# A change to a kernel

A Trainium2 kernel in raw Bass. Each change is traced through the code before it is run; then its result is given, and at the end why.

## The inputs

From the reference program:

~~~python
D_MODEL = 1024
BATCH = 1
SEQ = 256
DEPTH = 2
N_HEADS = 16
QK_NOPE_DIM = 64
QK_ROPE_DIM = 32
QK_DIM = QK_NOPE_DIM + QK_ROPE_DIM
V_HEAD_DIM = 64
Q_LORA_RANK = 384
KV_LORA_RANK = 256
ROPE_THETA = 10000.0
Q_BLOCK = 128
HYENA_WIDTH = 1024
HYENA_ORDER = 2
SHORT_CONV_WIDTH = 3
FILTER_EMB_DIM = 33
FILTER_HIDDEN = 64
DECAY_TARGET = 1e-2
FAST_DECAY_PCT = 0.3
SLOW_DECAY_PCT = 1.5
N_EXPERTS = 16
EC_CAPACITY_FACTOR = 2
EXPERT_FF = 1408
N_BRANCHES = 2
RMS_EPS = 1e-6
COL_Q = 0
COL_KV = COL_Q + Q_LORA_RANK
COL_KROPE = COL_KV + KV_LORA_RANK
COL_HYENA = COL_KROPE + QK_ROPE_DIM
COL_GATE = COL_HYENA + (HYENA_ORDER + 1) * HYENA_WIDTH
IN_COLS = COL_GATE + N_BRANCHES * D_MODEL
kernel_name = "hybrid_mla_hyena_ec_moe_encoder"
~~~

The reference program's inputs, by name, type and shape:

~~~text
x: float32 [1, 256, 1024]
norm1_w: float32 [2, 1024]
w_in: float32 [2, 1024, 5792]
q_a_norm_w: float32 [2, 384]
w_q_b: float32 [2, 384, 1536]
kv_a_norm_w: float32 [2, 256]
w_kv_b: float32 [2, 256, 2048]
q_norm_w: float32 [2, 96]
k_norm_w: float32 [2, 96]
short_conv_w: float32 [2, 3, 3072]
short_conv_b: float32 [2, 3072]
filt_w1: float32 [2, 33, 64]
filt_b1: float32 [2, 64]
filt_freq1: float32 [2, 64]
filt_w2: float32 [2, 64, 64]
filt_b2: float32 [2, 64]
filt_freq2: float32 [2, 64]
filt_w3: float32 [2, 64, 2048]
filt_skip: float32 [2, 2, 1024]
w_attn_branch: float32 [2, 1024, 1024]
w_hyena_branch: float32 [2, 1024, 1024]
w_out: float32 [2, 1024, 1024]
norm2_w: float32 [2, 1024]
router_w: float32 [2, 1024, 16]
expert_w_gate: float32 [2, 16, 1024, 1408]
expert_w_up: float32 [2, 16, 1024, 1408]
expert_w_down: float32 [2, 16, 1408, 1024]
~~~

## The kernel

This version passes the check below. Parts that the changes do not touch are left out, as marked.

~~~python
from contextlib import ExitStack
import concourse.bass as bass
from concourse import mybir
F32 = mybir.dt.float32
ALU = mybir.AluOpType
ACT = mybir.ActivationFunctionType
AX = mybir.AxisListType
ds = bass.ds
P = 128
D, S, DEPTH = 1024, 256, 2
SB, DB = S // P, D // P
NH, NOPE, ROPE, VD = 16, 64, 32, 64
# ... lines 13 to 91 left out
EP = 32
W_N = DB + DB * EP
def build(nc, x, vecs, fvecs, qkw_in, consts_in, decay_in, w_lat, w_q_b, units_in,
          filt12, filt3, filt3_next, w_ga, w_gbu, w_down, w_down_last, out):
    with ExitStack() as ctx:
# ... lines 97 to 114 left out
        ps_t = ctx.enter_context(nc.psum_tensor("ps", [P, 8, 512], F32))
        def bank(b, n=512, off=0, rows=P, row0=0):
            return ps_t[row0:row0 + rows, b, off:off + n]
# ... lines 118 to 154 left out
        mT = uT_t[:, 2048:4096].rearrange("p (i s) -> p i s", s=S)
# ... lines 156 to 223 left out
        tok_sum_dve w_sum_pool wout_psum xmid_dve n2_dve norm2_rms xn2_act xn2T_psum xn2T_dve xn2T_act lgT_psum lgT_dve lg_psum lmax_dve lexp_act
# ... lines 225 to 235 left out
        def _(sp):
            for L in range(DEPTH):
# ... lines 238 to 336 left out
                sp.wait_ge(s["lgT_psum"], (L + 1) * SB)
# ... lines 338 to 425 left out
        def _(pe):
            mm = nc.tensor.matmul
# ... lines 428 to 432 left out
            def unread(count):
                for _ in range(count):
                    mm(bank(7, S), late[:, 0:P], late[:, 0:S], start=True, stop=True)
            def filter_hidden(L, k):
                if k == 0:
                    pe.wait_ge(s["dft_in"], 16)
                    pe.wait_ge(s["filt_in"], 16 * (L + 1))
                    mm(bank(7, S), w12[L][0:33, 0:P], cst[0:33, C_FEAT:C_FEAT + S],
                       start=True, stop=True).then_inc(s["filt_psum"], 1)
                else:
                    pe.wait_ge(s["consts_in"], 16)
                    pe.wait_ge(s["sin_act"], 2 * L + 1)
                    mm(bank(7, S), w12[L][:, 64:64 + P], h1T[L], start=True, stop=True).then_inc(s["filt_psum"], 1)
            def filter_time(L, it):
# ... lines 447 to 452 left out
                for t in range(SB):
# ... lines 454 to 459 left out
                    m = mm(bank(t), h, w, start=True, stop=True)
# ... lines 461 to 464 left out
            def filter_spectrum(L, it, f, bank0):
# ... lines 466 to 468 left out
                for par in range(2):
                    m = mm(bank(bank0 + par, rows=NK), basis(par, f), hflt[L][it % 2][:, par], start=True, stop=True)
                m.then_inc(s["dft_psum"], 1)
            def filter_sum(L, it, b, off):
# ... lines 473 to 475 left out
                for j in range(4):
                    m = mm(bank(b, 1, off + j), habs[L][:, j * P:(j + 1) * P], ones, start=True, stop=True)
# ... lines 478 to 502 left out
            for L in range(DEPTH):
# ... lines 504 to 517 left out
                for t in range(SB):
                    for i in range(DB):
# ... lines 520 to 523 left out
                        mm(bank(4 + 2 * t, QR + ROPE), xw[:, i, t * P:(t + 1) * P], m1[:, i, 0:QR + ROPE],
                           start=i == 0, stop=i == DB - 1)
                    for i in range(DB):
                        m = mm(bank(5 + 2 * t, KVR), xw[:, i, t * P:(t + 1) * P], m1[:, i, QR + ROPE:LAT],
                               start=i == 0, stop=i == DB - 1)
                    if t == 0:
                        pe.wait_ge(s["r_dve"], L + 1)
                        for tt_ in range(SB):
                            m = mm(bank(2, P, tt_ * P), n1[:, tt_:tt_ + 1].to_broadcast([P, P]), ident, start=True, stop=True)
# ... lines 533 to 547 left out
                def half_block(b, k):
                    n, j = 1 + b // 4, b % 4
                    for i in range(4 * k, 4 * k + 4):
                        m = mm(bank(b % 2, S), unit8(L, n)[:, i, j * P:(j + 1) * P], xnT[:, i],
# ... lines 552 to 567 left out
                for g in range(6):
# ... lines 569 to 571 left out
                    for i in range(QB):
                        m = mm(bank((3 + g) % 7), latT[:, i, t * P:(t + 1) * P], m2[L][:, i, c * 512:(c + 1) * 512],
# ... lines 574 to 579 left out
                for g in range(8):
# ... lines 581 to 585 left out
                    for i in range(KVB):
                        m = mm(bank((3 + g % 6) % 7), latT[:, QB + i, t * P:(t + 1) * P], wkv[:, i, c * 512:(c + 1) * 512],
# ... lines 588 to 599 left out
                def gate_product(i, g, dst):
                    for k in range(DB):
                        m = mm(dst, unit8(L, 7 + 2 * (i // 4) + g)[:, k, i % 4 * P:(i % 4 + 1) * P], xnT[:, k],
# ... lines 603 to 611 left out
                def scores(G):
# ... lines 613 to 615 left out
                    for t in range(SB):
                        for hd in range(HEADS):
                            k = slice(NOPE * (hd % 2), NOPE * (hd % 2 + 1))
                            mm(bank(3 + hd, S, t * S), qkT[k, hd // 2, t * P:(t + 1) * P], qkT[k, hd // 2, S:2 * S],
                               start=t == 0, stop=False)
                    for t in range(SB):
                        for hd in range(HEADS):
                            k = slice(ROPE * hd, ROPE * (hd + 1))
                            m = mm(bank(3 + hd, S, t * S), qkT[k, 2, t * P:(t + 1) * P], qkT[k, 2, S:2 * S],
# ... lines 625 to 632 left out
                def values(G, pair):
# ... lines 634 to 637 left out
                    for kb in range(SB):
                        for hd in range(2):
                            m = mm(bank(7, S, rows=VD, row0=VD * hd), v_t[:, kb, (2 * g + hd) * VD:(2 * g + hd + 1) * VD],
# ... lines 641 to 686 left out
                def to_spectrum(it):
# ... lines 688 to 694 left out
                    for f in range(2):
                        for par in range(2):
                            m = mm(bank(2 * f + par, rows=NK), basis(par, f), z_t[:, c, par], start=True, stop=True)
                        m.then_inc(s["zf_psum"], 1)
                def from_spectrum(it):
# ... lines 700 to 702 left out
                    for j in range(4):
                        for par in range(2):
                            for f in range(2):
                                a = C_IF + (2 * par + f) * P
                                m = mm(bank(5 + j // 2, P, (j % 2) * S + par * P), yf[:, 2 * par + f, j * P:(j + 1) * P],
# ... lines 708 to 710 left out
                def branch(i, g):
                    c, j = i // 4, i % 4
                    n = 11 + 2 * c + g
                    if j == 0:
                        unit_arrived(L, n)
                    if i < 2 and g == 0:
                        pe.wait_ge(s["b_dve"], (L + 1) * 8)
                    elif i < 2:
                        pe.wait_ge(s["post_dve"], (L + 1) * 4 + FREE)
                    elif g == 0:
                        pe.wait_ge(s["merged_dve"], L * 8 + i - 1)
                    for k in range(DB):
                        m = mm(bank(2 * (i % 2) + 1, S, g * S), unit8(L, n)[:, k, j * P:(j + 1) * P],
                               (uT if g else aT)[:, k], start=k == 0, stop=k == DB - 1)
                    if g == 1:
                        m.then_inc(s["branch_psum"], 1)
                def own_filter(it):
                    if it < 3:
                        filter_time(0, it + 1)
                    for f in range(2):
                        filter_spectrum(0, it, f, 3 + 2 * f)
                    if it == 0:
                        pe.wait_ge(s["sig_act"], 1)
                    filter_sum(0, it, 2, 0)
                if L == 0:
                    filter_time(0, 0)
                    next_gates()
                    for it in range(3):
                        own_filter(it)
                    z_transposed(0)
                    for f in range(2):
                        filter_spectrum(0, 3, f, 3 + 2 * f)
                    z_transposed(1)
                    filter_sum(0, 3, 2, 0)
                else:
                    z_transposed(0)
                    next_gates()
                    z_transposed(1)
                next_gates()
                to_spectrum(0)
                next_gates()
                next_gates()
                to_spectrum(1)
                next_gates()
                from_spectrum(0)
                next_gates()
                z_transposed(2)
                next_gates()
                to_spectrum(2)
                next_gates()
                from_spectrum(1)
                next_gates()
                z_transposed(3)
                next_gates()
                to_spectrum(3)
                next_gates()
                from_spectrum(2)
                next_gates()
                branch(0, 0)
                next_gates()
                next_gates()
                from_spectrum(3)
                branch(1, 0)
                branch(0, 1)
                branch(1, 1)
                for i in range(2, DB):
                    branch(i, 0)
                    branch(i, 1)
                def product(b, rows, cols, k0=0, k1=4):
                    for k in range(k0, k1):
                        m = mm(bank(b), rows[:, k], cols[:, k * HW:(k + 1) * HW],
                               start=k == 0, stop=k == 3)
                    if k1 == 4:
                        m.then_inc(s["wout_psum"], 1)
                def rows_of(a, half, t):
                    return a[:, 4 * half:4 * half + 4, t * P:(t + 1) * P]
                def w_rows(n, half):
                    return unit(L, n)[:, 4 * HW * half:4 * HW * (half + 1)]
                def w_sum_ready(k):
                    pe.wait_ge(s["w_sum_pool"], L * 4 + k)
                def tok_sum_ready(k):
                    pe.wait_ge(s["tok_sum_dve"], L * 4 + k)
                def added(k):
# ... lines 794 to 813 stand in the diff
                       start=True, stop=True).then_inc(s["lg_psum"], 1)
                unit_arrived(L, 16)
                unit_arrived(L, 15)
                pe.wait_ge(s["sig_act"], (L + 1) * 8)
                pe.wait_ge(s["merged_dve"], L * 8 + 4)
                product(7, rows_of(mT, 0, 0), w_rows(16, 0))
                pe.wait_ge(s["merged_dve"], (L + 1) * 8)
                product(5, rows_of(mT, 1, 0), w_rows(16, 1))
                tok_sum_ready(1)
                w_sum_ready(1)
                product(6, rows_of(aT, 0, 0), wsum[0])
                tok_sum_ready(2)
                w_sum_ready(2)
                product(4, rows_of(aT, 1, 0), wsum[1])
                tok_sum_ready(3)
                added(4)
                product(7, rows_of(aT, 1, 1), w_rows(15, 1))
                pe.wait_ge(s["consts_in"], 16)
                x_transposed(0, 1)
                tok_sum_ready(4)
                w_sum_ready(3)
                added(5)
                product(5, rows_of(aT, 0, 1), w_rows(15, 0))
                x_transposed(0, 0)
# ... lines 838 to 851 stand in the diff
                    return mm(bank(4 + k), ident, x3[:, t, c * HW:(c + 1) * HW], start=True, stop=False)
                held(0)
                pe.wait_ge(s["aff_dve"], (L + 1) * SB)
                for t in range(SB):
                    m = tp(bank(0, P, t * P, rows=E), aff[:, t], ident)
                m.then_inc(s["affT_psum"], 1)
                pe.wait_ge(s["consts_in"], 16)
                for k in range(1, 4):
                    m = held(k)
                m.then_inc(s["x_held_psum"], 1)
                pe.wait_ge(s["left_dve"], L + 1)
                for t in range(SB):
                    m = tp(bank(1, E, t * E), work[:, t * P:(t + 1) * P], ident[0:E, 0:E])
                m.then_inc(s["leftT_psum"], 1)
                pe.wait_ge(s["dft_in"], 16)
                pe.wait_ge(s["picked_dve"], L + 1)
                tri = cst[:, C_TRI:C_TRI + P]
                mm(bank(0, SB * E, S), tri, picked, start=True, stop=False)
                mm(bank(0, E, S + E), ones.to_broadcast([P, P]), picked[:, 0:E], start=False,
                   stop=True).then_inc(s["rank_psum"], 1)
                def group(g, last):
                    pe.wait_ge(s["pick_dve"], L * NG + g + 1)
                    pe.wait_ge(s["xn2_act"], (L + 1) * SB)
                    pe.wait_ge(s["o_act"], L * E + g * GROUP + FREE)
                    pe.wait_ge(s["o_dve"], L * E + g * GROUP + FREE)
                    def picked_rows(b):
                        if b >= 2:
                            pe.wait_ge(s["xs_dve"], 4 * (L * NG + g) + b - 1 + FREE)
                        for i in (2 * b, 2 * b + 1):
                            for t in range(SB):
                                m = mm(bank(b % 2, P, (i % 2) * P), xn2[:, t, i * P:(i + 1) * P], pick[:, t],
                                       start=t == 0, stop=t == SB - 1)
                        m.then_inc(s["xs_psum"], 1)
                    picked_rows(0)
                    picked_rows(1)
                    if g:
                        picked_rows(2)
                        picked_rows(3)
                    for q in range(GROUP):
                        e = g * GROUP + q
                        n = L * E + e
                        def product(b, w, i):
                            for j in range(CT):
                                row, c0 = w[i], j * FT
                                if b == 3 and e == 1 and i >= DB - 2 and (i == DB - 1 or j >= 2):
                                    row, c0 = xt, (i - 1) * FF - HELD_AT + j * FT
                                elif b == 3 and e == 1 and i == DB - 3 and j < 3 and L == DEPTH - 1:
                                    row, c0 = cst, C_F + j * FT
                                m = mm(bank(b, QW[j], rows=CAP, row0=CAP * j), xs[:, i, q * CAP:(q + 1) * CAP],
                                       row[:, c0:c0 + QW[j]], start=i == 0, stop=i == DB - 1)
                            return m
                        home = int(second_home(L, e))
                        if home == 0:
                            pe.wait_ge(wga_in[0], L * 8 * E + 8 * e + 32)
                        elif L < DEPTH - 1 and e >= E - 2:
                            pe.wait_ge(wga_in[1], 8 * E + 16 * (e - E) + 96)
                        else:
                            pe.wait_ge(wga_in[1], L * (8 * E + 80) + 8 * (e - 1) + 80)
                        ahead = FILTER_STEPS[q]
                        if q == 2:
                            pe.wait_ge(s["wga_third_in"], 48 * (L + 1))
                        if L == DEPTH - 1 and last and q == GROUP - 1:
                            pe.wait_ge(s["wga_last_in"], 16)
                        pe.wait_ge(s["sil_act"], n + FREE)
                        for i in range(DB):
                            if e == 0 and i == 4:
                                picked_rows(2)
                                picked_rows(3)
                            if q == 0 and i % 2 == 0:
                                pe.wait_ge(s["xs_dve"], 4 * (L * NG + g) + i // 2 + 1 + FREE)
                            m = product(2, wg[home], i)
                            if e == 0 and i in (0, 3, 5):
                                m.then_inc(s["gate_rows"], 1)
                        m.then_inc(s["gate_done"], 1)
                        if last and L < DEPTH - 1 and ahead[0] is not None:
                            filter_ahead(L + 1, ahead[0], n)
                        pe.wait_ge(s["hid_dve"], n + FREE)
                        product(3, wu[home], 0).then_inc(s["gate_a"], 1)
                        pe.wait_ge(s["wgbu_in"], 16 * (L * E + 1 + e))
                        for i in range(1, DB):
# ... lines 932 to 937 left out
                            m = product(3, wu[home], i)
# ... lines 939 to 965 left out
                        for b in range(FB):
                            for c in range(2):
                                for j in range(len(TILES[b])):
                                    m = mm(bank(c, rows=CAP, row0=CAP * j),
# ... lines 970 to 983 left out
                def to_tokens(n, k, t, c):
                    if n - L * E < HELD:
                        mm(bank(4 + k), gselT[:, t * P:(t + 1) * P], o_sb[:, c * 512:(c + 1) * 512],
# ... lines 987 to 989 left out
                    mm(bank(6 + k % 2), gselT[:, t * P:(t + 1) * P], o_sb[:, c * 512:(c + 1) * 512],
                       start=True, stop=True).then_inc(s["y2_psum"], 1)
                def last_output(n):
                    def tiles(c, r0, r1):
                        for r in range(r0, r1):
                            b, j = r // CT, r % CT
                            m = mm(bank(5 - c % 2, QC, rows=CAP, row0=CAP * j), hT[:, b * P + CAP * j:b * P + CAP * (j + 1)],
# ... lines 997 to 999 left out
                    def quarter_to_tokens(c):
                        pe.wait_ge(s["x_dve"], n * 4 + max(c - 1, 0) + X_FREE)
                        for t in range(SB):
                            m = mm(bank(6 + c % 2, QC, t * QC), gselT[:, t * P:(t + 1) * P], o_sb[:, c * QC:(c + 1) * QC],
# ... lines 1004 to 1039 left out
        def _(act):
# ... lines 1041 to 1054 left out
            for L in range(DEPTH):
# ... lines 1056 to 1099 left out
                def odd_filter(M, it, banks):
                    n, c = it // 2, it % 2
                    for f in range(2):
                        act.wait_ge(s["dft_psum"], M * 8 + 2 * it + f + 1)
                        af(spec[M][0:NK, n, 2 + f, c * HW:(c + 1) * HW], bank(banks[f] + 1, rows=NK),
# ... lines 1105 to 1184 left out
                def odd_z(it):
                    if it >= 1:
                        act.wait_ge(s["prod_dve"], L * 4 + it)
                    for f in range(2):
                        act.wait_ge(s["zf_psum"], L * 8 + 2 * it + f + 1)
                        af(ab[:, 2 + f], bank(2 * f + 1, rows=NK), ACT.Copy).then_inc(s["odd_act"], 1)
# ... lines 1191 to 1223 left out
                def scaled_copies(t, b):
                    act.wait_ge(s["xn2T_psum"], L * 8 + 4 * t + (b + 2 * (1 - t)) % 4 + 1)
                    for i in (2 * b, 2 * b + 1):
                        m = af(aT[:, i, t * P:(t + 1) * P], bank(b, P, (i % 2) * S + t * P), ACT.Copy,
                               scale=fvec[:, W_N2 + i:W_N2 + i + 1])
                    m.then_inc(s["xn2T_act"], 1)
# ... lines 1230 to 1238 left out
                scaled_copies(0, 3)
                scaled_copies(0, 1)
# ... lines 1241 to 1243 left out
                scaled_copies(1, 1)
                squares(1, 1)
                root(1)
                scaled_copies(1, 3)
# ... lines 1248 to 1260 left out
                def expert(e, last, ahead=(), held=False):
# ... lines 1262 to 1265 left out
                    af(sil[0:ROWS_LAST, 2 * P:FT], bank(2, P, 2 * P, rows=ROWS_LAST),
# ... lines 1267 to 1304 left out
        def _(dve):
# ... lines 1306 to 1316 left out
            def sine_argument(L, k):
# ... lines 1318 to 1320 left out
                ts(a, bank(7, S, rows=64), vec[0:64, c:c + 1], vec[0:64, c + 1:c + 2], ALU.add, ALU.mult)
# ... lines 1322 to 1343 left out
            def filter_parts(L, it, banks, sums):
                n, c = it // 2, it % 2
                cs = slice(c * HW, (c + 1) * HW)
                for f in range(2):
                    dve.wait_ge(s["hodd_act"], L * 8 + 2 * it + f + 1)
                    even, odd = bank(banks[f], rows=NK), spec[L][0:NK, n, 2 + f, cs]
# ... lines 1350 to 1380 left out
            for L in range(DEPTH):
# ... lines 1382 to 1528 left out
                def sums(it):
                    dve.drain()
                    for f in range(2):
                        dve.wait_ge(s["odd_act"], L * 8 + 2 * it + f + 1)
                        even, odd = bank(2 * f, rows=NK), ab[:, 2 + f]
# ... lines 1534 to 1567 left out
                        for r in range(2):
                            k = n * DB + b0 + r
                            m = stt(uT[:, b0 + r], uT[:, b0 + r], hinv[:, k:k + 1], uT[:, 8 * (n + 1) + b0 + r],
                                    ALU.mult, ALU.mult)
                    m.then_inc(s["post_dve"], 1)
                sums(0)
                products(0)
                spectrum(0)
                sums(1)
                gate_z(0)
                products(1)
                spectrum(1)
                sums(2)
                gate_z(1)
                products(2)
                spectrum(2)
                sums(3)
                products(3)
                gate_z(2)
                spectrum(3)
                gate_z(3)
                for i in range(DB):
                    dve.wait_ge(s["sig_act"], L * 8 + i + 1)
                    dve.wait_ge(s["branch_psum"], L * 8 + i + 1)
                    gm = gm_t[:, i % 2]
                    tt(gm, sg[i], bank(2 * (i % 2) + 1), ALU.mult)
                    dve.drain()
                    tt(mT[:, i], gm[:, 0:S], gm[:, S:2 * S], ALU.add).then_inc(s["merged_dve"], 1)
                def rows_of(a, half, t):
                    return a[:, 4 * half:4 * half + 4, t * P:(t + 1) * P]
                def token_sum(out, a, b, op):
                    tt(out, a, b, op).then_inc(s["tok_sum_dve"], 1)
                def x_add(t, c, b, products):
                    dve.wait_ge(s["wout_psum"], L * 7 + products)
                    xc = x3[:, t, c * 512:(c + 1) * 512]
                    tt(xc, xc, bank(b), ALU.add).then_inc(s["xmid_dve"], 1)
                def scaled_copies(t, b):
                    dve.wait_ge(s["xn2T_psum"], L * 8 + 4 * t + (b + 2 * (1 - t)) % 4 + 1)
                    for i in (2 * b, 2 * b + 1):
                        m = ts(aT[:, i, t * P:(t + 1) * P], bank(b, P, (i % 2) * S + t * P),
                               fvec[:, W_N2 + i:W_N2 + i + 1], None, ALU.mult)
                    m.then_inc(s["xn2T_dve"], 1)
                def logits_by_k(t):
                    dve.wait_ge(s["lgT_psum"], L * SB + t + 1)
                    copy(lgT[:, t * P:(t + 1) * P], bank(4, P, t * P)).then_inc(s["lgT_dve"], 1)
                def inverse_norm(t):
                    dve.wait_ge(s["norm2_rms"], L * SB + t + 1)
                    recip(n2[:, t:t + 1], n2[:, 2 + t:3 + t]).then_inc(s["n2_dve"], 1)
                def largest(t):
                    dve.wait_ge(s["lg_psum"], L * SB + t + 1)
                    reduce(lmax[:, t:t + 1], bank(5 + t, E, t * E), AX.X, ALU.max, negate=True)
                    dve.drain()
                    tt(lmax[:, t:t + 1], lmax[:, t:t + 1], n2[:, t:t + 1], ALU.mult).then_inc(s["lmax_dve"], 1)
                def affinities(t):
                    dve.wait_ge(s["lexp_act"], L * SB + t + 1)
                    recip(lmax[:, 2 + t:3 + t], lmax[:, 2 + t:3 + t])
                    dve.drain()
                    ts(aff[:, t], aff[:, t], lmax[:, 2 + t:3 + t], None, ALU.mult).then_inc(s["aff_dve"], 1)
                dve.drain()
                token_sum(rows_of(aT, 0, 0), rows_of(mT, 0, 1), rows_of(mT, 1, 1), ALU.add)
                dve.drain()
                token_sum(rows_of(aT, 1, 0), rows_of(aT, 0, 0), rows_of(mT, 0, 0), ALU.subtract)
                for t, c in ((0, 1), (0, 0), (1, 0), (1, 1)):
                    x_add(t, c, 7, 1)
                dve.drain()
                token_sum(rows_of(aT, 1, 1), rows_of(mT, 1, 0), rows_of(aT, 1, 0), ALU.subtract)
                token_sum(rows_of(aT, 0, 1), rows_of(mT, 0, 0), rows_of(mT, 0, 1), ALU.subtract)
                dve.drain()
                x_add(0, 1, 5, 2)
                x_add(0, 0, 6, 3)
                x_add(1, 0, 6, 3)
                dve.drain()
                for t, c in ((0, 0), (1, 0), (1, 1)):
                    x_add(t, c, 4, 4)
                dve.drain()
                x_add(0, 0, 7, 5)
                dve.wait_ge(s["fvec_in"], 16 * (L + 1))
                scaled_copies(0, 2)
                dve.drain()
                x_add(1, 0, 5, 6)
# ... lines 1648 to 1659 stand in the diff
                affinities(0)
                affinities(1)
                dve.wait_ge(s["affT_psum"], L + 1)
                left = bank(0, S, rows=E)
                for _ in range(CAP // 8):
                    nc.vector.max(top8, left)
                    dve.drain()
                    m = nc.vector.match_replace(work, top8, left, -1.0)
                    dve.drain()
                    left = work
                m.then_inc(s["left_dve"], 1)
                dve.wait_ge(s["leftT_psum"], L + 1)
                ts(picked, bank(1, SB * E), 0.0, None, ALU.is_lt).then_inc(s["picked_dve"], 1)
                dve.wait_ge(s["rank_psum"], L + 1)
                dve.drain()
                tt(pos_flat, picked, bank(0, SB * E, S), ALU.mult)
                dve.drain()
                def group(g, last, first=False):
                    for t in range(SB):
                        m = tt(pick[:, t].rearrange("p (q c) -> p q c", q=GROUP),
                               cst[:, C_IOTA:C_IOTA + P].rearrange("p (q c) -> p q c", q=GROUP),
                               pos[:, t, ds(g * GROUP, GROUP)].unsqueeze(2).to_broadcast([P, GROUP, CAP]),
                               ALU.is_equal)
                    m.then_inc(s["pick_dve"], 1)
                    for b in range(4):
                        dve.wait_ge(s["xs_psum"], 4 * (L * NG + g) + b + 1)
                        tt(xs[:, 2 * b:2 * b + 2], bank(b % 2, S).rearrange("p (i c) -> p i c", i=2),
                               fvec[:, W_N2 + 2 * b:W_N2 + 2 * b + 2].unsqueeze(2).to_broadcast([P, 2, P]),
                               ALU.mult).then_inc(s["xs_dve"], 1)
                    for q in range(GROUP):
                        e = g * GROUP + q
                        n = L * E + e
                        for t in range(SB):
                            m = ts(gsel[:, t], cst[:, C_IOTA:C_IOTA + P], pos[:, t, ds(e, 1)],
                                   aff[:, t, ds(e, 1)], ALU.is_equal, ALU.mult)
                        m.then_inc(s["gsel_dve"], 1)
                        if last and L < DEPTH - 1 and FILTER_STEPS[q][0] is not None:
                            filter_ahead(L + 1, FILTER_STEPS[q][0])
                        dve.wait_ge(s["sil_act"], n + 1 + FREE)
                        dve.wait_ge(s["up_done"], n + 1 + FREE)
                        tt(hid_e[:, 0:2 * P], sil[:, 0:2 * P], bank(3, 2 * P), ALU.mult)
                        tt(hid_e[0:ROWS_LAST, 2 * P:FT], sil[0:ROWS_LAST, 2 * P:FT],
                           bank(3, P, 2 * P, rows=ROWS_LAST), ALU.mult).then_inc(s["hid_dve"], 1)
                        dve.wait_ge(s["hT_psum"], n + 1)
                        held = first and q < HELD
                        copy(hT[:, 0:2 * P + ROWS_LAST], bank(1 if held else 5, 2 * P + ROWS_LAST)).then_inc(s["hT_dve"], 1)
                        if last and L < DEPTH - 1:
                            filter_ahead(L + 1, FILTER_STEPS[q][1])
                        if last and q == GROUP - 1:
                            last_output(n)
                            return
                        dve.wait_ge(s["o_psum"], n + 1 + FREE)
                        copy(o_sb[:, 512:1024], bank(1)).then_inc(s["o_dve"], 1)
                        for k in range(4):
                            t, c = k // 2, k % 2
                            if held and q < HELD - 1:
                                continue
                            dve.wait_ge(s["y2_psum"], n * 4 + k + 1)
                            xc = x3[:, t, c * 512:(c + 1) * 512]
                            if held:
                                copy(xc, bank(4 + k)).then_inc(s["x_dve"], HELD)
                            else:
                                tt(xc, xc, bank(6 + k % 2), ALU.add).then_inc(s["x_dve"], 1)
                def last_output(n):
                    def added(c):
                        dve.wait_ge(s["y2_psum"], n * 4 + c + 1)
                        xc = x3[:, :, c * QC:(c + 1) * QC]
                        tt(xc, xc, bank(6 + c % 2).rearrange("p (t c) -> p t c", t=SB), ALU.add).then_inc(s["x_dve"], 1)
                    dve.wait_ge(s["o_quarter_psum"], L * 3 + 2)
                    copy(o_sb[:, QC:2 * QC], bank(4, QC)).then_inc(s["o_second_dve"], 1)
                    added(0)
                    dve.wait_ge(s["o_quarter_psum"], L * 3 + 3)
                    copy(o_sb[:, 2 * QC:3 * QC], bank(5, QC)).then_inc(s["o_dve"], 1)
                    for c in range(1, 4):
                        added(c)
                group(0, False, True)
                with dve.Fori(1, NG - 1) as g:
                    group(g, False)
                group(NG - 1, True)
def constants():
# ... lines 1740 to 1768 left out
    c[:, C_SUM:C_SUM + E] = np.arange(P)[:, None] % EP == np.arange(E)[None]
# ... lines 1770 to 1775 left out
def kernel(**inputs):
# ... lines 1777 to 1793 left out
    router = np.pad(k_major(a["router_w"]), ((0, 0), (0, 0), (0, 0), (0, EP - E)))
# ... lines 1795 to 1804 left out
    def half(w, c0):
        return w[..., c0:c0 + HW].reshape(DEPTH, P, UNIT)
    w_a, w_h, w_o = k_major(a["w_attn_branch"]), k_major(a["w_hyena_branch"]), k_major(a["w_out"])
    for c in range(2):
        units += [half(w_in, hy0 + p * D + c * HW) for p in range(3)]
    for c in range(2):
        units += [half(w_in, gate0 + c * HW), half(w_in, gate0 + D + c * HW)]
    for c in range(2):
        units += [half(w_a, c * HW), half(w_h, c * HW)]
    units += [half(w_o, 0), half(w_o, HW)]
# ... lines 1815 to 1839 left out
~~~

## The check

Each version is built for the chip and then run in the instruction-level simulator with its race detector on. The run must end, and the outputs must be finite and agree with the reference within bounds. A version can fail by a data race, a semaphore race, a deadlock, NaN or inf, wrong values, a read of memory that it has not written, or a refusal by the build. The simulator fills memory that was never written with NaN and refuses most reads of bytes that still belong to an earlier tile. The race detector takes semaphore waits and drains, with what follows from them, as order. Queue order serves between TensorE's matmuls and transposes, except in the row-tile case below; on another engine it does not order a compute instruction's write after an earlier compute instruction's read, whatever the distance. It also counts as data races, when nothing orders them, two engines on one PSUM bank and 32-partition quadrant, reads included; two matmuls from different row tiles of one tiling mode into one bank and quadrant; and two Pool instructions in which different Q7 cores both read or both write the same 16 partitions, the cores being counted from each operand's start partition. A wait on an engine's compute instruction covers its earlier compute instructions. Most reads of SBUF or PSUM bytes last written under another tensor's name are refused, padding included.

## Change 1, to the kernel above

~~~diff
--- before.py
+++ after.py
@@ -794,20 +794,23 @@
                     pe.wait_ge(s["xmid_dve"], L * 14 + k)
                 def x_transposed(t, c):
                     added(((11, 5), (12, 14))[t][c])
+                    if t == 1:
+                        pe.wait_ge(s["xn2T_dve"], 4 * L + 2 - c)
+                        pe.wait_ge(s["xn2T_act"], 4 * L + 2 - c)
                     for b in (2 * c, 2 * c + 1):
                         for i in (2 * b, 2 * b + 1):
                             m = tp(bank(b, P, i % 2 * S + t * P), x3[:, t, i * P:(i + 1) * P], ident)
                         m.then_inc(s["xn2T_psum"], 1)
-                def logits_by_k(t):
-                    for n in range(DB):
-                        i = (n + 4 * (1 - t)) % DB
-                        if n % 4 == 0:
-                            pe.wait_ge(s["xn2T_dve"], 4 * L + 2 * t + 1 + n // 4)
-                            pe.wait_ge(s["xn2T_act"], 4 * L + 2 * t + 1 + n // 4)
-                        m = mm(bank(4, P, t * P, rows=EP, row0=EP * (i % 4)),
+                def logits_half(t, half):
+                    pe.wait_ge(s["xn2T_dve"], 4 * L + 2 * t + 1 + half)
+                    pe.wait_ge(s["xn2T_act"], 4 * L + 2 * t + 1 + half)
+                    for n in range(4):
+                        i = n + 4 * (half if t else 1 - half)
+                        m = mm(bank(4, P, t * P, rows=EP, row0=EP * n),
                                fvec[:, W_RT + i * EP:W_RT + (i + 1) * EP], aT[:, i, t * P:(t + 1) * P],
-                               start=n < 4, stop=n >= 4)
-                    m.then_inc(s["lgT_psum"], 1)
+                               start=half == 0, stop=half == 1)
+                    if half:
+                        m.then_inc(s["lgT_psum"], 1)
                 def logits(t):
                     pe.wait_ge(s["lgT_dve"], 2 * L + t + 1)
                     mm(bank(5 + t, E, t * E), lgT[:, t * P:(t + 1) * P], cst[:, C_SUM:C_SUM + E],
@@ -838,14 +841,15 @@
                 w_sum_ready(4)
                 added(7)
                 product(6, rows_of(mT, 1, 1), w_rows(16, 1), 0, 2)
+                x_transposed(1, 0)
+                product(6, rows_of(mT, 1, 1), w_rows(16, 1), 2, 4)
                 pe.wait_ge(s["fvec_in"], 16 * (L + 1))
-                logits_by_k(0)
-                x_transposed(1, 0)
-                product(6, rows_of(mT, 1, 1), w_rows(16, 1), 2, 3)
+                logits_half(0, 0)
+                logits_half(0, 1)
+                x_transposed(1, 1)
+                logits_half(1, 0)
                 logits(0)
-                product(6, rows_of(mT, 1, 1), w_rows(16, 1), 3, 4)
-                x_transposed(1, 1)
-                logits_by_k(1)
+                logits_half(1, 1)
                 logits(1)
                 def held(k):
                     t, c = k // 2, k % 2
@@ -1648,12 +1652,12 @@
                 scaled_copies(0, 0)
                 x_add(1, 1, 5, 6)
                 inverse_norm(0)
+                scaled_copies(1, 0)
+                dve.drain()
+                x_add(1, 1, 6, 7)
                 logits_by_k(0)
-                scaled_copies(1, 0)
+                scaled_copies(1, 2)
                 largest(0)
-                dve.drain()
-                x_add(1, 1, 6, 7)
-                scaled_copies(1, 2)
                 inverse_norm(1)
                 logits_by_k(1)
                 largest(1)
~~~

### Trace

1. Hunks in order.
 - PE `x_transposed`: for t == 1 it gains waits on `xn2T_dve` and `xn2T_act` at 4L+2-c. It touches PSUM banks 2c and 2c+1.
 - PE `logits_by_k(t)` becomes `logits_half(t, half)`. It writes bank 4, columns t*128 to t*128+127, in four 32-row strips, and increments `lgT_psum` on half 1.
 - PE call order: `x_transposed(1, 0)` moves ahead of the t=0 logits, the last `product(6, ...)` is finished earlier, and `logits_half(1, 0)` is placed before `logits(0)`.
 - DVE order: `scaled_copies(1, 0)`, a drain and `x_add(1, 1, 6, 7)` now precede `logits_by_k(0)`; `scaled_copies(1, 2)` precedes `largest(0)`.

2. New waits in `x_transposed`. DVE increments `xn2T_dve` once per `scaled_copies`, in the order (0,2), (0,0), (1,0), (1,2). ACT does (0,3), (0,1), (1,1), (1,3). For c=0, banks 0 and 1 are rewritten in columns 128-255 and 384-511, and the wait is 4L+2, which covers (0,0) on bank 0 and (0,1) on bank 1. For c=1, banks 2 and 3 are written after 4L+1, which covers (0,2) and (0,3). Does a t=0 reader remain on these banks? No: each bank's single t=0 reader is inside the count. Closed by those two `wait_ge` lines.

3. Transpose counts. The readers wait for L*8+4t+(b+2(1-t))%4+1. With t=0, b=2,3,0,1 gives 1,2,3,4; with t=1, b=0,1,2,3 gives 5,6,7,8. PE still issues (0,1), (0,0), (1,0), (1,1), which produces banks 2,3,0,1 and then 0,1,2,3. The counts match.

4. `logits_half` indices. For t=0, half 0 gives i = n+4 = 4..7 and half 1 gives 0..3. For t=1, half 0 gives 0..3 and half 1 gives 4..7. Strip n receives i with i%4 == n, as before. The waits are 4L+1 and 4L+2 for t=0, and 4L+3 and 4L+4 for t=1, each covering the copies into the `aT` blocks read. `start=half == 0` opens each strip once and half 1 accumulates. Does the t=1 start damage the t=0 sums? By the Trainium skill's PSUM page a first matmul clears only written bits, not data, over the bank and quadrant, and t=0 has finished accumulating by then. The values hold.

5. The split `product(6, ...)`. k=0,1 run, then the transposes into banks 0 and 1, then k=2,3 with stop at k=3 and `wout_psum` at 7. No other matmul enters bank 6 in between, so the group stays whole. The preceding reader of bank 6 is `x_add(1, 0, 6, 3)`, the 7th `xmid_dve`, and `added(7)` covers it.

6. Progress on both queues.
 - `x_transposed(1, 0)` needs `xmid_dve` 12 (`x_add(1, 0, 5, 6)`) and `xn2T_dve` 2. DVE supplies both before anything that needs new PE work.
 - DVE `scaled_copies(1, 0)` needs `xn2T_psum` 5, from `x_transposed(1, 0)`. `x_add(1, 1, 6, 7)` needs `wout_psum` 7, issued right after those transposes.
 - `logits_by_k(0)` needs `lgT_psum` 1, from `logits_half(0, 1)`. `x_transposed(1, 1)` needs `xmid_dve` 14, already given by DVE.
 - `scaled_copies(1, 2)` needs 7, from `x_transposed(1, 1)`. `largest(0)` needs `lg_psum` 1, from `logits(0)`, which needs `lgT_dve` 1.
 - `logits_half(1, 1)` needs `xn2T_dve` 4, given before `largest(0)`.
 No cycle shows in the printed lines.

7. DVE hazards. `x_add(1, 1, 5, 6)` and `x_add(1, 1, 6, 7)` both update the same x3 block, and the moved `dve.drain()` stands between them. `scaled_copies(1, 0)` overwrites aT half 0, token block 1, which `product(5, rows_of(aT, 0, 1), ...)` read. That product precedes the transposes in PE order, and `xn2T_psum` 5 covers it. Closed.

8. Bank 4, the buffer shared by both t. DVE reads it in `copy(lgT[:, t * P:(t + 1) * P], bank(4, P, t * P)).then_inc(s["lgT_dve"], 1)`. For t=0 that covers columns 0-127 on all 128 partitions. PE writes columns 128-255 for t=1 in all four quadrants. Does anything make `logits_half(1, 0)` follow the t=0 copy?
 - In the earlier order `logits(0)` stood before `logits_by_k(1)`, and its `pe.wait_ge(s["lgT_dve"], 2 * L + t + 1)` made PE wait for the copy. In the new order `logits_half(1, 0)` comes first and `logits(0)` after it.
 - Waits on PE between `logits_half(0, 1)` and the first t=1 matmul, for L=0: `xmid_dve` >= 14, `xn2T_dve` >= 1, `xn2T_act` >= 1, then `xn2T_dve` >= 3 and `xn2T_act` >= 3.
 - On DVE, increment 3 of `xn2T_dve` is `scaled_copies(1, 0)` and increment 14 of `xmid_dve` is `x_add(1, 1, 6, 7)`. Both now stand before `logits_by_k(0)`. Seeing them says nothing about the copy, which comes later on the queue.
 - `xn2T_act` 3 is ACT's `scaled_copies(1, 1)`, waiting on `xn2T_psum` 6. Lines 1241-1243 before it are left out; none of the printed lines tie it to `lgT_dve`.

9. The copy and the matmuls touch different columns; does that save them? The Trainium skill's PSUM page states that TensorE writing and VectorE reading one bank and 32-partition quadrant collide even at disjoint columns, and the check counts this as a data race. Strips n=0..3 are the four quadrants, and the copy spans all four. For L=1 the counts shift to 18 for `xmid_dve` 14+14=28 and `xn2T_dve` 7, with the same gap. Correction: the L=1 thresholds are simply `xmid_dve` 28, `xn2T_dve` 7 and `xn2T_act` 7; the relation to `logits_by_k(0)` is the same.

10. Remaining places. `logits_half(1, 1)` follows `logits(0)`, so it is ordered after the t=0 copy. `logits(0)` writes bank 5, whose last reader `x_add(1, 1, 5, 6)` precedes the awaited copy on DVE. `logits(1)` writes bank 6 after `lgT_dve` 2, later than `x_add(1, 1, 6, 7)`. `held(0)` writes bank 4 after `logits(1)`, which waited for the t=1 copy. These close.

11. Weighing: values, counts and progress hold, but the t=0 copy out of bank 4 and the first four t=1 matmuls into bank 4 have no ordering between them in either layer. The race detector works from waits, so this does not depend on timing. The forecast is a PSUM bank conflict between DVE and PE, reported as a data race in layer 0.

Verdict before the run: it fails with a data race (chance of passing: 4 in 100).

### Result

The version failed with a data race.

~~~text
PsumBankConflict: PSUM bank conflict (core 0): PE WRITE(ps) and the earlier DVE READ(ps) both use PSUM bank 4, partitions 0-31, and nothing orders them: the earlier instruction is DVE instruction #368 and engine PE is only synchronized with DVE instructions through #367.
Prior Instruction I-8184 : DVE TensorCopy wait:S[lgT_psum]>=1 out=[dt.float32@region_set+25728:[[27136, 128], [1, 128]]] in=[dt.float32@ps_set+2048:[[4096, 128], [1, 128]]]  update:S[lgT_dve]++1
Current Instruction I-1641 :  PE Matmult wait:S[xn2T_act]>=3 out=[dt.float32@ps_set+2176:[[4096, 32], [1, 128]]] in=[dt.float32@region_set+16000:[[27136, 128], [1, 128]], dt.float32@fvec_set+8:[[264, 128], [1, 32]]] start_tensor_calc=True stop_tensor_calc=False tile_size=(128, 32) tile_position=(0, 0) 
~~~

## Trying a fix

Step 8 found it: DVE #368 is the t=0 `copy` from bank 4, PE's matmul is `logits_half(1, 0)`, and `xn2T_act` 3 follows no `lgT_dve`. A repair needs order or separate banks; bank 7 for t=1 keeps `logits_half(1, 0)` ahead of `logits(0)`.

~~~diff
--- before.py
+++ after.py
@@ -807,5 +807,5 @@
                     for n in range(4):
                         i = n + 4 * (half if t else 1 - half)
-                        m = mm(bank(4, P, t * P, rows=EP, row0=EP * n),
+                        m = mm(bank(4 + 3 * t, P, t * P, rows=EP, row0=EP * n),
                                fvec[:, W_RT + i * EP:W_RT + (i + 1) * EP], aT[:, i, t * P:(t + 1) * P],
                                start=half == 0, stop=half == 1)
@@ -1614,5 +1614,5 @@
                 def logits_by_k(t):
                     dve.wait_ge(s["lgT_psum"], L * SB + t + 1)
-                    copy(lgT[:, t * P:(t + 1) * P], bank(4, P, t * P)).then_inc(s["lgT_dve"], 1)
+                    copy(lgT[:, t * P:(t + 1) * P], bank(4 + 3 * t, P, t * P)).then_inc(s["lgT_dve"], 1)
                 def inverse_norm(t):
                     dve.wait_ge(s["norm2_rms"], L * SB + t + 1)
~~~

The t=1 sums and their copy move to bank 7, so the t=0 copy has bank 4 alone. Bank 7's last printed reader, `x_add(0, 0, 7, 5)`, is `xmid_dve` 11, covered by the wait for 14. The next printed writer, `held(3)`, follows `logits(1)` and its wait for the t=1 copy. No count changes. A left-out reader of bank 7 or a second fault hidden by the first remains a small risk; passing is likely. Chance of passing: 88 in 100.

The patched version passed the check.

The run confirms that the patched version passes the simulator check, race detector included; it was not run on a chip. The patch cures the fault: the t=1 strips and their copy use bank 7. It adds no wait and keeps the change's order on both queues. What it gives up is bank 7, occupied until the t=1 copy ends. No left-out use of bank 7 raised an error.

## Why change 1 failed

Two engines may not use one PSUM bank and 32-partition quadrant unordered, disjoint columns included; the check states this, and so does the Trainium skill's PSUM page. Before the change, `logits(0)` stood before `logits_by_k(1)`, and its wait on `lgT_dve` gave the order. That page measured TensorE-write against VectorE-read raising `PSUM_COLLISION` with wrong data read, so a chip is exposed whenever the two overlap.

The trace in hindsight. Step 8 decided it, with the wait on `lgT_dve` that the new order had moved behind the matmuls; step 9 supplied the bank-and-quadrant rule. One statement is false: step 9's "For L=1 the counts shift to 18 for `xmid_dve`"; the threshold is 14+14=28, as the same step then says. The left-out ACT lines were an open doubt in step 8; the message settles it, since the matmul had its `xn2T_act` wait and still nothing ordered it after the copy. The failing version stopped in layer 0, so its L=1 case was not reached; the patched version ran to the end.

To carry over. When matmuls into a shared PSUM bank are moved ahead of a call that contains a wait, check whether that wait was what ordered them after another engine's read or write in the same bank and 32-partition quadrant, even if the columns differ.
